# A change to a kernel

A Trainium2 kernel in Tile. Each change is traced through the code before it is run; then its result is given, and at the end why.

## The inputs

From the reference program:

~~~python
D_MODEL = 1024
BATCH = 1
SEQ = 256
DEPTH = 2
RET_HEADS = 4
RET_DK = 256
RET_DV = 512
RET_CHUNK = 128
ROPE_BASE = 10000.0
GN_EPS = 1e-5
NSA_HEADS = 16
NSA_KV_GROUPS = 2
NSA_HD = 64
CMP_LEN = 32
CMP_STRIDE = 16
CMP_HIDDEN = 256
SEL_BLOCK = 64
SEL_TOPK = 8
WINDOW = 512
NSA_Q_BLOCK = 64
FORCED_SCORE = 1e4
REL_BUCKETS = 32
REL_MAX_DIST = 128
FFN_HIDDEN = -(-8 * D_MODEL // (3 * 256)) * 256
EPS = 1e-6
NEG_INF = -1e30
SPLIT_SIZES = (RET_HEADS * RET_DK, RET_HEADS * RET_DK, RET_HEADS * RET_DV, RET_HEADS * RET_DV,
               NSA_HEADS * NSA_HD, 6 * NSA_KV_GROUPS * NSA_HD, 3 * NSA_HEADS, D_MODEL, D_MODEL)
C_IN = sum(SPLIT_SIZES)
CHUNK = 64
Q_BLOCK = 128
HEAD_DIM = 64
A_HEADS = 4
B_HEADS = 8
C_HEADS = 8
IDX_HEADS = 4
IDX_DIM = 64
TOPK_MAX = 256
N_BRANCHES = 3
D_FF = 4 * D_MODEL
PLE_DIM = 256
ROPE_THETA = 10000.0
A_QK = A_HEADS * 2 * HEAD_DIM
A_V = A_HEADS * 2 * HEAD_DIM
A_WIDTH = A_V
B_WIDTH = B_HEADS * HEAD_DIM
C_WIDTH = C_HEADS * HEAD_DIM
def setup_inputs(seed=0):
    out = dict(first_inputs(seed))
    for name, value in second_inputs(seed + 1).items():
        if name != "x":
            out[name + "_2"] = value
    return out
def setup_inputs(seed=0):
    import zlib
    import numpy as np
    out = dict(_drawn_inputs(seed))
    spreads = {}
    factors = {'norm_mix_g': 3.096,
     'cmp_pos_k': 8.0,
     'cmp_pos_v': 4.785,
     'norm_ffn_g': 3.227,
     'norm_final_g': 3.292,
     'a_q_norm_2': 2.772,
     'a_k_norm_2': 3.012,
     'a_lambda_2': 2.74,
     'c_q_norm_2': 8.0,
     'c_k_norm_2': 8.0,
     'idx_k_norm_2': 3.05,
     'ple_norm_2': 6.29}
    for name, (base, spread) in spreads.items():
        noise = np.random.default_rng([zlib.crc32(name.encode()), seed]).standard_normal(out[name].shape)
        drawn = base * np.exp(spread * noise) if base else spread * noise
        out[name] = __import__('jax').numpy.asarray(drawn.astype(out[name].dtype))
    for name, factor in factors.items():
        out[name] = (out[name] * factor).astype(out[name].dtype)
    return out
~~~

## The kernel

This version passes the check below. Parts that the changes do not touch are left out, as marked.

~~~python
import math
from contextlib import ExitStack
import numpy as np
import concourse.bass as bass
import concourse.tile as tile
from concourse import mybir
from concourse._compat import with_exitstack
F32 = mybir.dt.float32
F32R = mybir.dt.float32r
I32 = mybir.dt.int32
AF = mybir.ActivationFunctionType
OP = mybir.AluOpType
# ... lines 13 to 21 left out
def _const_arrays():
# ... lines 23 to 49 left out
    pack(2, [("chunkm", cm), ("strict", sb),
# ... lines 51 to 62 left out
NB_RAW, NB_HI, NB_U, NB_Z, NB_W, NB_S = 4, 5, 20, 6, 8, 24
# ... lines 64 to 69 left out
def tile_kernel(ctx: ExitStack, tc: tile.TileContext, A: dict, out: bass.AP, dbg=None):
# ... lines 71 to 75 left out
    st = ctx.enter_context(tc.tile_pool(name="stream", bufs=1))
# ... lines 77 to 80 left out
    def u(shape, dt=F32):
        return up.tile(shape, dt, name="u", tag="u", bufs=NB_U)
    def zt(shape, dt=F32):
        return up.tile(shape, dt, name="z", tag="z", bufs=NB_Z)
    def w2(shape, dt=F32):
        return up.tile(shape, dt, name="w", tag="w", bufs=NB_W)
# ... lines 87 to 110 left out
    def act(o, i, func, bias=0.0, scale=1.0, accum_out=None):
        nc.scalar.activation(o, i, func, bias=bias, scale=scale, accum_out=accum_out)
# ... lines 113 to 116 left out
        use("A", ns, [o, accum_out], [i, bias, scale])
    def copy_a(o, i, scale=1.0):
        act(o, i, AF.Copy, scale=scale)
    def vec(outs, ins, n=None):
        use("V", (n or width(outs[0])) / 0.96 + 70, outs, ins)
    def tt(out, in0, in1, op):
        nc.vector.tensor_tensor(out=out, in0=in0, in1=in1, op=op)
        vec([out], [in0, in1])
# ... lines 125 to 129 left out
        vec([o], [i, s1, s2])
    def stt(out, in0, scalar, in1, op0, op1):
        nc.vector.scalar_tensor_tensor(out=out, in0=in0, scalar=scalar, in1=in1, op0=op0, op1=op1)
        vec([out], [in0, scalar, in1])
    def copy_v(o, i):
        nc.vector.tensor_copy(o, i)
        vec([o], [i])
    def add_max(o, a, b, m, init):
        nc.vector.tensor_tensor_reduce(out=o, in0=a, in1=b, op0=OP.add, op1=OP.min, scale=-1.0, scalar=init,
                                       accum_out=m)
        vec([o, m], [a, b, init])
    def sum_x(o, i):
        nc.vector.tensor_reduce(out=o, in_=i, axis=AX.X, op=OP.add)
        vec([o], [i], width(i))
    def recip(o, i):
        nc.vector.reciprocal(o, i)
        vec([o], [i], 8 * width(o))
    def mm(o, lhsT, rhs, start, stop):
        nc.tensor.matmul(o, lhsT, rhs, start=start, stop=stop, skip_group_check=True)
        n = width(rhs)
        if rhs.dtype == F32R:
            ns = n / 2.4 * (1 if n >= 256 else 4)
        else:
            ns = n / 0.6 * (0.5 if width(lhsT) == 64 else 1)
        use("P", ns, [o], [lhsT, rhs])
    cts = {}
    def consts(pool, group):
        cts[group] = pool.tile(list(CONSTS[f"const_{group}"].shape), F32, name=f"const{group}")
        nc.sync.dma_start(cts[group], A[f"const_{group}"])
    def C(name):
        g, o, n = CW[name]
        return cts[g][:, o:o + n]
    mhalf = cp.tile([128, 16], F32, name="mhalf")
    nc.vector.memset(mhalf, -0.5)
    def power(o, i, n):
        nc.gpsimd.tensor_tensor(o, i, mhalf[:, :n], op=OP.pow)
        use("G", 100 + 190 * n, [o], [i])
    def transpose(o, i):
# ... lines 168 to 174 stand in the diff
    def split(src, hi, lo, scale=1.0):
        copy_a(hi, src, scale)
        lo_of(lo, src, hi, scale)
    def stack(src, scale=1.0):
        q = u([128, 4, 256], F32R)
        v = q.rearrange("p (c e) n -> p c e n", e=2)
        for e in range(2):
            s, o = slice(64 * e, 64 * e + 64), slice(64 - 64 * e, 128 - 64 * e)
            copy_a(v[s, :, e, :], src[s], scale)
# ... lines 184 to 198 stand in the diff
            self.width, self.first, self.active, self.queue = 2, [], [], []
        def add(self, g, front=False):
            (self.first if front else self.queue).append([g, 0.0])
        def fill(self):
            while len(self.active) < self.width and self.queue:
                self.active.append(self.queue.pop(0))
        def advance(self, g):
            step[0] = 0.0
            try:
                idle = next(g[0])
                g[1] = eng["P"] + 0.5 if idle else max(step[0], eng["P"]) + MARGIN
                return not idle
            except StopIteration:
                (self.first if g in self.first else self.active).remove(g)
                self.fill()
                return True
        def pump(self):
            self.fill()
            p0 = eng["P"]
            while eng["P"] - p0 < PUMP_PE and max(eng["V"], eng["A"]) < eng["P"] + BACKLOG:
                done = False
                for g in self.first + self.active:
                    if g[1] <= eng["P"]:
                        done = self.advance(g) or done
                if not done:
                    return
        def finish(self):
            self.until(lambda: not (self.first or self.active or self.queue))
        def until(self, cond):
            self.fill()
            waiting = []
            while not cond():
                due = [g for g in self.first + self.active if g not in waiting]
                if not due:
                    assert self.queue
                    self.active.append(self.queue.pop(0))
                    waiting = []
# ... lines 236 to 249 left out
    def load(spec):
        w2d, r0, nk, c0, c, runs, stride, raw_only = spec
# ... lines 252 to 259 left out
        hi = st.tile([128, nk, runs * c], F32R, name="whi", tag="whi", bufs=NB_HI)
        lo = st.tile([128, nk, runs * c], F32R, name="wlo", tag="wlo", bufs=NB_HI)
        done_at[key(raw)] = arrival()
        done_at[key(hi)] = done_at[key(lo)] = 0.0
        split(raw, hi, lo)
        raw_free.append(done_at[key(lo)])
        return hi, lo
# ... lines 267 to 287 left out
    def spec(w2d, r0, nk, c0, c, runs=1, stride=0, raw_only=False):
        return (w2d, r0, nk, c0, c, runs, stride, raw_only)
    class Act:
        def __init__(self, nkt, alloc=u):
            self.hi, self.lo = [], []
            for i in range((nkt + 3) // 4):
                self.hi.append(alloc([128, 4, 256], F32R))
                self.lo.append(alloc([128, 4, 256], F32R))
        def H(self, k):
            return self.hi[k // 4][:, k % 4, :]
        def L(self, k):
            return self.lo[k // 4][:, k % 4, :]
    S = {}
    def proj_T(w2d, c0, ncols, x, nkt, evac, r0=0, runs=1, stride=0):
        cw = 256 // runs
        for ci, c in enumerate(range(0, ncols, cw)):
            box = {}
            for k0 in range(0, nkt, 4):
                nk = min(4, nkt - k0)
                def fn(pc, ci=ci, k0=k0, nk=nk, box=box):
                    if k0 == 0:
                        box["b"] = bank([128, 2, 256])
                    hi, lo = pc
                    xx = S[x]
                    for k in range(nk):
                        kk = k0 + k
                        for ct in range(2):
                            cs = slice(128 * ct, 128 * ct + 128)
                            wh, wl = hi[:, k, cs], lo[:, k, cs]
# ... lines 317 to 323 left out
    def part_N(acc, xx, kk, nkt, t, pc, k, first):
        hi, lo = pc
        s = slice(128 * t, 128 * t + 128)
        mm(acc, xx.H(kk)[:, s], hi[:, k, :], first, False)
        mm(acc, xx.H(kk)[:, s], lo[:, k, :], False, False)
        mm(acc, xx.L(kk)[:, s], hi[:, k, :], False, kk == nkt - 1)
    def proj_N(w2d, c0, c, x, nkt, evac, runs=1, stride=0, tmajor=False, between=None):
# ... lines 331 to 349 left out
        if tmajor:
            for j, (k0, nk) in enumerate(ks):
                items.append(Item(lambda pc, a=(j, k0, nk), src=items[held[j]]: fn(src.pc, *a, (1,)), None, held[j]))
# ... lines 353 to 365 left out
    class Down:
# ... lines 367 to 369 left out
        def part(self, k, f, pc, kk, t, c, cs):
            if self.acc is None:
                self.acc = [[bank([128, 512]) for _ in range(2)] for _ in range(2)]
            hi, lo = pc
            s = slice(128 * t, 128 * t + 128)
            o = self.acc[t][c]
            mm(o, f.H(k)[:, s], hi[:, kk, cs], k == 0, False)
            mm(o, f.H(k)[:, s], lo[:, kk, cs], False, False)
            mm(o, f.L(k)[:, s], hi[:, kk, cs], False, k == self.n - 1)
        def bulk(self, ks, f):
            for k in ks:
                def fn(pc, k=k):
                    for t in range(2):
                        for c in range(2):
                            self.part(k, S[f], pc, 0, t, c, slice(512 * c, 512 * c + 512))
                items.append(Item(fn, spec(self.w, 128 * k, 1, 0, 1024)))
        def ends(self, f, norm):
            k0 = self.n - self.tail
            whole = slice(0, 512)
# ... lines 389 to 398 left out
            for t in range(2):
                for i, j in enumerate(pairs):
# ... lines 401 to 406 left out
                    else:
                        items.append(Item(lambda pc, fn=fn, src=items[held[i]]: fn(src.pc), None, held[i]))
# ... lines 409 to 412 left out
    def bcast_row(q, tile_ap, src_ap, n):
        q.dma_start(tile_ap, bass.AP(tensor=src_ap.tensor, offset=src_ap.offset, ap=[[0, 128], [1, n]]))
    class Norm:
        def __init__(self, row, dst):
            self.g = u([128, D])
            bcast_row(nc.sync, self.g, row, D)
# ... lines 419 to 421 left out
        def half(self, t, c):
            sq = w2([128, 512])
            act(sq, x[:, t, 512 * c:512 * c + 512], AF.Square, scale=1.0 / 32.0, accum_out=self.ss[t][:, c:c + 1])
        def scale(self, t):
# ... lines 426 to 428 left out
            for c in range(2):
                cs = slice(512 * c, 512 * c + 512)
                self.xn[t, c] = x[:, t, cs] if self.dst is None else w2([128, 512])
                stt(out=self.xn[t, c], in0=x[:, t, cs], scalar=r, in1=self.g[:, cs], op0=OP.mult, op1=OP.mult)
        def turn(self, t):
            s_ = slice(128 * t, 128 * t + 128)
            for c in range(2):
# ... lines 436 to 438 left out
                split(b, self.dst.hi[c][:, :, s_], self.dst.lo[c][:, :, s_])
        def add(self, t, c, acc):
            cs = slice(512 * c, 512 * c + 512)
            tt(out=x[:, t, cs], in0=x[:, t, cs], in1=acc, op=OP.add)
            self.half(t, c)
            if c:
                self.scale(t)
# ... lines 446 to 461 left out
    def dump(name, src):
        if name in dbg:
            nc.sync.dma_start(dbg[name], src)
    def open_pool(key):
        def f():
            S[key + "_cm"] = tc.tile_pool(name=key, bufs=1)
            S["bp"] = S[key + "_cm"].__enter__()
# ... lines 469 to 476 left out
    def block1_constants():
        bp = S["bp"]
        consts(bp, 1)
        S["KH"] = [bp.tile([128, 528], F32R, name=f"kh{g}") for g in range(2)]
        S["KL"] = [bp.tile([128, 528], F32R, name=f"kl{g}") for g in range(2)]
        S["bd"] = dr.tile([128, 16, 256], F32, name="bd")
        S["biasc"] = bp.tile([128, 2, 16, 16], F32, name="biasc")
        bg.add(make_bias())
    def make_bias():
        bp = S["bp"]
# ... lines 487 to 509 left out
        for g in range(2):
# ... lines 511 to 519 left out
            for j, rv in enumerate(rvs):
# ... lines 521 to 523 left out
                copy_a(bq, b)
# ... lines 525 to 537 left out
    def block1_layer(i):
        w = A["w_in"][i]
        kvf, flags = {}, set()
        R = {}
        def setup():
            bp = S["bp"]
            R["vnat"] = bp.tile([128, 2, 256], F32, name="vnat")
            R["gates"] = bp.tile([128, 2, 48], F32, name="gates")
            R["vblk"] = [bp.tile([64, 4, 64], F32, name=f"vblk{g}") for g in range(2)]
            R["pn"] = []
            for j, nm in enumerate(("cmp_pos_k", "cmp_pos_v")):
                pn = w2([32, 2, 64])
                for d in range(2):
                    nc.gpsimd.dma_start(pn[:, d, :], A[nm][i])
                R["pn"].append(pn)
            R["posT"] = bp.tile([128, 2, 32], F32, name="posT")
            R["wk"], R["wv"] = bp.tile([128, 2, 128], F32, name="wk"), bp.tile([128, 2, 64], F32, name="wv")
            for d in range(2):
                nc.gpsimd.dma_start(R["wk"][:, :, 64 * d:64 * d + 64], A["cmp_w2_k"][i].rearrange("(k p) d -> p k d", p=128))
            nc.gpsimd.dma_start(R["wv"], A["cmp_w2_v"][i].rearrange("(k p) d -> p k d", p=128))
        def pos_turn():
            b = bank([128, 2, 32])
            for j in range(2):
                transpose(b[:, j, :], R["pn"][j].rearrange("p d c -> p (d c)"))
            copy_v(R["posT"], b)
        def ev_values(t, acc):
            gates = R["gates"]
            copy_a(R["vnat"][:, t, :], acc[:, 128:384])
            act(gates[:, t, :], acc[:, 384:432], AF.Tanh, scale=0.5)
# ... lines 567 to 569 left out
        def ev_keys(ci, acc):
            for g in range(2):
                s = slice(64 * g, 64 * g + 64)
                for a in range(2):
                    kh, kl = (z[g][:, 272 * a:272 * a + 256].rearrange("p (b n) -> p b n", b=2) for z in (S["KH"], S["KL"]))
                    src = acc[s, :, 128 * a:128 * a + 128]
                    for d in range(2):
                        o = slice(64 * d, 64 * d + 64)
                        copy_a(kh[o], src)
                    for d in range(2):
                        o = slice(64 * d, 64 * d + 64)
                        lo_of(kl[o], src, kh[s], 1.0)
        def ev_cmp(ci, acc):
            for j in range(2):
                f = w2([128, 16, 32])
                nc.vector.memset(f, 0.0)
                for g in range(2):
                    s = slice(64 * g, 64 * g + 64)
                    src = acc[s, j, :].rearrange("p (n l r) -> p r l n", l=8, r=2)
                    pp = R["posT"][s, j, :].rearrange("p (l r) -> p r l", r=2)
                    for par in range(2):
                        o = slice(64 * par, 64 * par + 64)
                        for v in range(2):
                            tt(out=f[o, 8 * v:8 * v + 8, 16 * g:16 * g + 15], in0=src[:, par, :, v:v + 15],
                               in1=pp[:, par, 8 * v:8 * v + 8][:, :, None].to_broadcast([64, 8, 15]), op=OP.add)
# ... lines 595 to 609 left out
        def compress_end(j, b):
            if j == 0:
# ... lines 612 to 615 left out
                for k in range(2):
                    mm(b, R["wk"][:, k, :], gk[:, k, :], k == 0, k == 1)
                for g in range(2):
                    split(b[:, 16 * g:16 * g + 16], S["KH"][g][:, 256:272], S["KL"][g][:, 256:272])
            else:
# ... lines 621 to 623 left out
                for k in range(2):
                    copy_v(gv[:, k], gk[:, k, :, None, :].to_broadcast([128, 2, 4, 16]))
                yield
                b = bank([64, 2, 64])
                for g in range(2):
                    for k in range(2):
                        mm(b[:, g, :], gv[:, k, g].rearrange("p r n -> p (r n)"), R["wv"][:, k, :],
                           g == 0 and k == 0, g == 1 and k == 1)
                for g in range(2):
                    tt(out=R["vblk"][g], in0=b[:, g, None, :].to_broadcast([64, 4, 64]),
                       in1=C("vmask")[:64, :, None].to_broadcast([64, 4, 64]), op=OP.mult)
            flags.add(j)
            yield
        QS = {}
# ... lines 638 to 644 left out
        def nsa_head(qd, hh):
# ... lines 646 to 648 left out
            KH, KL, gates, vnat, vblk, biasc = S["KH"], S["KL"], R["gates"], R["vnat"], R["vblk"], S["biasc"]
            bias = S["bp"].tile([128, 256], F32, name="bias", bufs=4)
# ... lines 651 to 653 left out
            Z = zt([128, 800])
            nm, sm = small([128, 8]), small([128, 8])
            for t in (1, 0):
                lq = QS[qd][:, hh, 128 * t:128 * t + 128]
                S0 = bank([128, 272])
                mm(S0, lq, KH[g][:, :272], True, False)
                mm(S0, lq, KL[g][:, :272], False, True)
                if t == 1:
                    S1 = bank([128, 256])
                    mm(S1, lq, KH[g][:, 272:], True, False)
                    mm(S1, lq, KL[g][:, 272:], False, True)
                z0, n = 272 * t, 128 * (t + 1)
                bo = 128 if t == 0 else 0
                for br in range(2):
                    zb = z0 + n * br
                    m = nm[:, 4 * t + 1 + br:4 * t + 2 + br]
                    m0 = small([128, 1]) if t == 1 else m
                    add_max(Z[:, zb:zb + 128], S0[:, 128 * br:128 * br + 128], bias[:, bo:bo + 128], m0, 3e38)
                    if t == 1:
                        add_max(Z[:, zb + 128:zb + 256], S1[:, 128 * br:128 * br + 128], bias[:, 128:256], m, m0)
                    act(Z[:, zb:zb + n], Z[:, zb:zb + n], AF.Exp, scale=-1.0, bias=m,
                        accum_out=sm[:, 4 * t + 1 + br:4 * t + 2 + br])
                zb = z0 + 2 * n
                add_max(Z[:, zb:zb + 16], S0[:, 256:272], biasc[:, t, :, h], nm[:, 4 * t:4 * t + 1], 3e38)
                act(Z[:, zb:zb + 16], Z[:, zb:zb + 16], AF.Exp, scale=-1.0, bias=nm[:, 4 * t:4 * t + 1],
# ... lines 679 to 687 left out
            tt(out=r3, in0=r3, in1=gates[:, :, 3 * h:3 * h + 3], op=OP.mult)
            for t in range(2):
                z0, n = 272 * t, 128 * (t + 1)
                for br in range(2):
                    zb = z0 + n * br
                    rr = r[:, 4 * t + 1 + br:4 * t + 2 + br]
                    if t:
                        copy_a(Z[:, zb:zb + n], Z[:, zb:zb + n], rr)
                    else:
                        ts(Z[:, zb:zb + n], Z[:, zb:zb + n], rr, None, op0=OP.mult)
                ts(Q["Pc"][:, t, 16 * hh:16 * hh + 16], Z[:, z0 + 2 * n:z0 + 2 * n + 16], r[:, 4 * t:4 * t + 1],
# ... lines 699 to 702 left out
            for br in range(2):
                transpose(b[:, br, 0, :], Z[:, 128 * br:128 * br + 128])
                transpose(b[:, br, 1, :], Z[:, 272 + 256 * br:272 + 256 * br + 128])
            b1 = bank([128, 2, 128])
            for br in range(2):
                transpose(b1[:, br, :], Z[:, 400 + 256 * br:400 + 256 * br + 128])
            copy_a(PT[:, :512], b.rearrange("p a b n -> p (a b n)"))
# ... lines 710 to 715 left out
            O = Q["O"]
            e, c = hh % 2, hh // 2
            o = slice(64 * e, 64 * e + 64)
            for br in range(2):
                vs = slice(128 * br + 64 * g, 128 * br + 64 * g + 64)
# ... lines 721 to 735 left out
            split(O, onT.hi[k0 // 4][:, k0 % 4:k0 % 4 + 2, :], onT.lo[k0 // 4][:, k0 % 4:k0 % 4 + 2, :])
# ... lines 737 to 739 left out
        def rope_ev(store, h, then=None):
            def f(ci, acc):
                cos2, sin2 = (C(z)[:, None, :].to_broadcast([128, 2, 256]) for z in ("cosT", "sinT"))
                a, bb, o = w2([128, 2, 256]), w2([128, 2, 256]), w2([128, 2, 256])
                tt(out=a, in0=acc, in1=cos2, op=OP.mult)
                tt(out=bb, in0=acc, in1=sin2, op=OP.mult)
                tt(out=o[:, 0, :], in0=a[:, 0, :], in1=bb[:, 1, :], op=OP.subtract)
                tt(out=o[:, 1, :], in0=bb[:, 0, :], in1=a[:, 1, :], op=OP.add)
                q = u([128, 2, 2, 256], F32R)
                split(o, q[:, 0], q[:, 1])
# ... lines 750 to 753 left out
        def v_ev(h):
            def f(t, acc):
                if t == 0:
                    vr[h] = (u([128, 2, 512], F32R), u([128, 2, 512], F32R))
                split(acc, vr[h][0][:, t, :], vr[h][1][:, t, :])
                vr[h, t] = True
            return f
        def g_ev(h):
            def f(t, acc):
# ... lines 763 to 765 left out
                act(t_, acc, AF.Tanh, scale=0.5)
# ... lines 767 to 769 left out
        def retention(h):
# ... lines 771 to 775 left out
            for m in range(2):
                for j in range(2):
                    kh, kl = (k[:, z, j, 128 * m:128 * m + 128] for z in range(2))
                    mm(b[:, m, :], kh, q[:, 0, j, :], m == 0 and j == 0, False)
                    mm(b[:, m, :], kh, q[:, 1, j, :], False, False)
                    mm(b[:, m, :], kl, q[:, 0, j, :], False, m == 1 and j == 1)
            s = w2([128, 384])
            tt(out=s[:, :256], in0=b[:, 0, :], in1=decay[:, h, :], op=OP.mult)
            tt(out=s[:, 256:], in0=b[:, 1, 128:], in1=decay[:, h, :128], op=OP.mult)
            sh, sl = w2([128, 384], F32R), w2([128, 384], F32R)
            split(s, sh, sl)
# ... lines 787 to 789 left out
            vh, vl = vr[h]
            step[0] = done_at[key(vl)]
# ... lines 792 to 797 left out
            for n in range(2):
                O = bank([128, 512])
                ms = [(0, 128 * n)] + ([(1, 256)] if n else [])
                for j, (m, c) in enumerate(ms):
                    cs = slice(c, c + 128)
                    mm(O, sh[:, cs], vh[:, m, :], j == 0, False)
                    mm(O, sh[:, cs], vl[:, m, :], False, False)
                    mm(O, sl[:, cs], vh[:, m, :], False, j == len(ms) - 1)
# ... lines 806 to 818 left out
                act(y, O, AF.Identity, scale=rs, bias=nb)
                while (h, n) not in sg:
                    yield True
                tt(out=y, in0=y, in1=sg[h][:, n, :], op=OP.mult)
# ... lines 823 to 826 left out
                ns = slice(128 * n, 128 * n + 128)
                if h < 3:
                    copy_a(retT[h][:, :, ns], b)
                else:
                    split(b, ret[h][0][:, :, ns], ret[h][1][:, :, ns])
# ... lines 832 to 857 left out
        def ret_splits():
            for h in range(3):
# ... lines 860 to 862 left out
                split(retT.pop(h), *ret[h])
                kept["split", h] = True
# ... lines 865 to 871 left out
        def ev_ma(c):
            def f(ci, acc):
                ma[c] = w2([128, 2, 256])
                act(ma[c], acc, AF.Tanh, scale=0.5)
# ... lines 876 to 880 left out
        def ev_mb(ci, acc):
            act(part(G, ci), acc, AF.Tanh, scale=0.5)
        def ev_yn(c, acc):
            s = w2([128, 2, 256])
            stt(out=s, in0=half_of(G, c), scalar=1.0, in1=acc, op0=OP.add, op1=OP.mult)
            tt(out=s, in0=s, in1=half_of(M, c), op=OP.add)
            cs = slice(2 * (c % 2), 2 * (c % 2) + 2)
            m = S["mixT"]
            split(s, m.hi[c // 2][:, cs, :], m.lo[c // 2][:, cs, :], 0.5)
        do(lambda: bg.add(ret_splits(), True))
        do(lambda: S.update(ret=RetAct))
        for c in range(4):
            proj_T(w, 7984 + 256 * c, 256, "hT", 8, ev_ma(c))
            if c == 1:
                do(bg.until, lambda: all(z in kept for z in (("split", 0), ("split", 1), ("split", 2), ("ret", 3))))
# ... lines 896 to 919 left out
        def ev_ab(t, acc):
            s = w2([128, 256])
            act(s, acc[:, :256], AF.Silu)
            tt(out=s, in0=s, in1=acc[:, 256:], op=OP.mult)
# ... lines 924 to 927 left out
            def later():
# ... lines 929 to 932 left out
                tsl = slice(128 * t, 128 * t + 128)
                split(b, fs[:, 0, :, tsl], fs[:, 1, :, tsl])
                yield
            bg.add(later())
        def ev_a(ci, acc):
            R["s"] = w2([128, 2, 256])
            act(R["s"], acc, AF.Silu)
        def ev_b(c):
            def f(ci, acc):
                s = R["s"]
                tt(out=s, in0=s, in1=acc, op=OP.mult)
                fs = S["hid"].f[c] = u([128, 2, 2, 256], F32R)
                split(s, fs[:, 0], fs[:, 1])
# ... lines 946 to 962 left out
    def block2_constants():
        bp = S["bp"]
        consts(bp, 2)
        lat = C("later").rearrange("p (a k) -> p a k", a=2)
        S["later"] = bp.tile([128, 2, 128], F32R, name="later")
        copy_a(S["later"], lat)
        pi_ = bp.tile([128, 2], I32, name="posi")
        nc.gpsimd.dma_start(pi_, A["positions_2"].rearrange("b (t p) -> p (b t)", p=128))
        pf = bp.tile([128, 2], F32, name="posf")
        copy_v(pf, pi_)
        ang, kk, wr = (bp.tile([128, 2, 32], F32, name=f"ang{j}") for j in range(3))
        cosn, sinn, sneg = (bp.tile([128, 2, 32], F32, name=f"trig{j}") for j in range(3))
        for t in range(2):
            ts(ang[:, t, :], C("inv"), pf[:, t:t + 1], None, op0=OP.mult)
        ts(kk, ang, 1.0 / (2.0 * math.pi), None, op0=OP.mult)
        ts(kk, kk, 12582912.0, None, op0=OP.add)
        ts(kk, kk, -12582912.0, None, op0=OP.add)
        rest, parts = 2.0 * math.pi, []
        for _ in range(7):
            e = 2.0 ** (math.floor(math.log2(rest)) - 5)
            parts.append(math.floor(rest / e) * e)
            rest -= parts[-1]
        for c in parts:
            stt(out=ang, in0=kk, scalar=-c, in1=ang, op0=OP.mult, op1=OP.add)
        lim = 3.1415925
        ts(kk, ang, math.pi / 2, None, op0=OP.add)
        ts(wr, kk, math.pi, -2.0 * math.pi, op0=OP.is_gt, op1=OP.mult)
        tt(out=kk, in0=kk, in1=wr, op=OP.add)
        for a, o in ((ang, sinn), (kk, cosn)):
            ts(a, a, lim, -lim, op0=OP.min, op1=OP.max)
            act(o, a, AF.Sin)
        ts(sneg, sinn, -1.0, None, op0=OP.mult)
        S["trig"] = (cosn, sinn, sneg)
    def block2_layer(i):
        w = A["w_in_2"][i]
        lam_init = 0.8 - 0.6 * math.exp(-0.3 * i)
        R, QK, V, KI, G, ready = {}, {}, {}, {}, {n: {} for n in "abc"}, set()
        def setup():
            bp = S["bp"]
            cosn, sinn, sneg = S["trig"]
            gn = w2([128, 6, 64])
# ... lines 1004 to 1011 stand in the diff
            lam = bp.tile([128, 1], F32, name="lam")
            R.update(subl=subl, GC=GC, GS=GS, lam=lam)
            R["iw"] = bp.tile([128, 2, 4], F32, name="iwt")
            R["selb"] = [bp.tile([128, 128 * (t + 1)], F32, name=f"selb{t}") for t in range(2)]
            S["yT"] = {n: Act(4) for n in "abc"}
            S.update({"y" + n: S["yT"][n] for n in "abc"})
            def tables():
                for j in (0, 2):
                    ts(gn[:, j, :], gn[:, j, :], 0.125, None, op0=OP.mult)
                for dst, d0, g0, tr in ((GC, 0, 0, cosn), (GC, 32, 32, cosn), (GS, 0, 32, sneg), (GS, 32, 0, sinn)):
                    tt(out=dst[:, :, :, d0:d0 + 32],
                       in0=gn[:, :, g0:g0 + 32][:, :, None, :].to_broadcast([128, 6, 2, 32]),
                       in1=tr[:, None, :, :].to_broadcast([128, 6, 2, 32]), op=OP.mult)
                ts(subl, subl, 1.0 - lam_init, None, op0=OP.mult)
                lpp = w2([128, 2, 64])
                tt(out=lpp, in0=lp[:, 0::2, :], in1=lp[:, 1::2, :], op=OP.mult)
                ls = small([128, 2])
                sum_x(ls, lpp)
                act(ls, ls, AF.Exp)
                tt(out=lam, in0=ls[:, 0:1], in1=ls[:, 1:2], op=OP.subtract)
                ts(lam, lam, lam_init, None, op0=OP.add)
            R["tables"] = tables
        def rope(src, j, nh, norm_, dst):
            GC, GS = R["GC"], R["GS"]
            s3 = src.rearrange("p t (h d) -> p t h d", d=64)
            xn = s3
            if norm_:
                sq = w2([128, 2, nh, 64])
                act(sq, s3, AF.Square, scale=0.125)
                ss, r = small([128, 2, nh]), small([128, 2, nh])
                sum_x(ss, sq)
                ts(ss, ss, EPS, None, op0=OP.add)
                power(r.rearrange("p t h -> p (t h)"), ss.rearrange("p t h -> p (t h)"), 2 * nh)
                yield
                xn = w2([128, 2, nh, 64])
                tt(out=xn, in0=s3, in1=r[:, :, :, None].to_broadcast([128, 2, nh, 64]), op=OP.mult)
            sh = [128, 2, nh, 32]
            bb = w2([128, 2, nh, 64])
            tt(out=bb[:, :, :, :32], in0=xn[:, :, :, 32:], in1=GS[:, j, :, None, :32].to_broadcast(sh), op=OP.mult)
            tt(out=bb[:, :, :, 32:], in0=xn[:, :, :, :32], in1=GS[:, j, :, None, 32:].to_broadcast(sh), op=OP.mult)
            tt(out=dst, in0=xn, in1=GC[:, j, :, None, :].to_broadcast([128, 2, nh, 64]), op=OP.mult)
            tt(out=dst, in0=dst, in1=bb, op=OP.add)
# ... lines 1054 to 1069 left out
        def ev_v(name):
            def f(t, acc):
                if t == 0:
                    V[name] = S["bp"].tile([128, 2, 512], F32, name="V", bufs=2)
                copy_a(V[name][:, t, :], acc)
# ... lines 1075 to 1077 left out
        def ev_idx(t, acc):
            if t == 0:
                KI["raw"] = zt([128, 2, 324])
            copy_a(KI["raw"][:, t, :], acc)
            if t == 1:
                bg.add(select(KI["raw"]), True)
        def select(raw):
            R["tables"]()
# ... lines 1086 to 1092 left out
            copy_v(rd, r2.to_broadcast([128, 2, 2, 64]))
            ts(R["iw"], raw[:, :, 320:324], 0.5, None, op0=OP.mult)
# ... lines 1095 to 1099 left out
            split(b, kih, kil)
            yield
            for t in range(2):
                n = 128 * (t + 1)
                sc = zt([128, 256])
                for hp in range(2):
                    b = bank([128, 2, 256])
                    for e in range(2):
                        lq = iq[:, 2 * hp + e, 128 * t:128 * t + 128]
                        mm(b[:, e, :], lq, kih, e == 0, False)
                        mm(b[:, e, :], lq, kil, False, e == 1)
                    r = w2([128, 2, 256])
                    act(r, b, AF.Relu)
                    for e in range(2):
                        wh = R["iw"][:, t, 2 * hp + e:2 * hp + e + 1]
                        if hp == 0 and e == 0:
                            ts(sc[:, :n], r[:, e, :n], wh, None, op0=OP.mult)
                        else:
                            stt(out=sc[:, :n], in0=r[:, e, :n], scalar=wh, in1=sc[:, :n], op0=OP.mult, op1=OP.add)
                    yield
                tt(out=sc[:, :n], in0=sc[:, :n], in1=C("chunkm")[:, 256 - n:], op=OP.add)
                for rd in range(8):
                    m8 = small([128, 8])
                    nc.vector.max(out=m8, in_=sc[:, :n])
                    nc.vector.match_replace(out=sc[:, :n], in_to_replace=m8, in_values=sc[:, :n], imm_value=-3e38)
                    vec([sc], [], 2 * n + 70)
                    if rd % 4 == 3:
                        yield
                ts(R["selb"][t], sc[:, :n], -1e38, NEG, op0=OP.is_gt, op1=OP.mult)
                yield
            ready.add("sel")
        def transposes(z):
            b = bank([128, 384])
            for c in range(3):
                transpose(b[:, 128 * c:128 * c + 128], z[:, 128 * c:128 * c + 128])
            pt = w2([128, 384])
            copy_a(pt, b)
            return pt
        def wait(*names):
            while not all(n in ready for n in names):
                yield True
        turn, outs, kept = {}, {}, {}
        def in_turn(key, n):
            while turn.get(key, 0) != n:
                yield True
        def diff(ch, hh):
            yield from wait(("aq", ch), ("ak", ch), "av")
            q, (kh, kl) = QK["aq", ch], QK["ak", ch]
            chunkm = C("chunkm")
            h = 2 * ch + hh
            Z = zt([128, 2, 384])
            nm, sm = small([128, 4]), small([128, 4])
            for t in (1, 0):
                n, z0 = 128 * (t + 1), 128 * t
                b = bank([128, 2, 256])
# ... lines 1155 to 1161 stand in the diff
                    act(Z[:, c, z0:z0 + n], Z[:, c, z0:z0 + n], AF.Exp, scale=-1.0, bias=nm[:, j:j + 1],
                        accum_out=sm[:, j:j + 1])
            yield
            r = small([128, 4])
            recip(r, sm)
            ts(r[:, 1::2], r[:, 1::2], R["lam"], None, op0=OP.mult)
            for t in range(2):
                sg_ = slice(128 * t, 128 * t + 128 * (t + 1))
                copy_a(Z[:, 1, sg_], Z[:, 1, sg_], r[:, 2 * t + 1:2 * t + 2])
                stt(out=Z[:, 0, sg_], in0=Z[:, 0, sg_], scalar=r[:, 2 * t:2 * t + 1], in1=Z[:, 1, sg_],
                    op0=OP.mult, op1=OP.subtract)
            yield
            pt = transposes(Z[:, 0, :])
            yield
            yield from in_turn(("a", ch), hh)
            if hh == 0:
                outs["a", ch] = bank([128, 2, 2, 128])
            O = outs["a", ch]
            hs = slice(128 * h, 128 * h + 128)
            av = V["av"]
            mm(O[:, hh, 0, :], pt[:, :128], av[:, 0, hs], hh == 0, False)
            mm(O[:, hh, 1, :], pt[:, 128:256], av[:, 0, hs], False, False)
            mm(O[:, hh, 1, :], pt[:, 256:], av[:, 1, hs], False, hh == 1)
            turn["a", ch] = hh + 1
            if hh == 0:
                return
            O4 = O.rearrange("p h t d -> p (h t) d")
            sq = w2([128, 4, 128])
            act(sq, O4, AF.Square)
            ss, r = small([128, 4]), small([128, 4])
            sum_x(ss, sq)
            ts(ss, ss, 1.0 / 128, EPS, op0=OP.mult, op1=OP.add)
# ... lines 1194 to 1208 stand in the diff
            yield from wait(("bq", ch), ("bk", ch), "bv")
            kst, (qh, ql) = QK["bk", ch], QK["bq", ch]
            later, strict = S["later"], C("strict")
            z = zt([128, 2, 384])
# ... lines 1213 to 1222 stand in the diff
            act(L, z, AF.Abs)
            act(L, L, AF.Exp, scale=-1.0)
            act(L, L, AF.Ln, bias=1.0)
            yield
            stt(out=lb, in0=z, scalar=0.0, in1=L, op0=OP.min, op1=OP.subtract)
            stt(out=L, in0=z, scalar=0.0, in1=L, op0=OP.max, op1=OP.add)
            nh, nl = u([128, 2, 384], F32R), u([128, 2, 384], F32R)
            split(L, nh, nl)
            yield
            P0, P1 = bank([128, 2, 256]), bank([128, 2, 128])
            mm(P0, later[:, 0, :], nh[:, :, :256], True, False)
            mm(P0, later[:, 0, :], nl[:, :, :256], False, False)
            mm(P0[:, :, 128:], later[:, 1, :], nh[:, :, 256:], False, False)
            mm(P0[:, :, 128:], later[:, 1, :], nl[:, :, 256:], False, True)
            mm(P1, later[:, 0, :], nh[:, :, 256:], True, False)
            mm(P1, later[:, 0, :], nl[:, :, 256:], False, True)
            tt(out=lb[:, :, :256], in0=lb[:, :, :256], in1=P0, op=OP.subtract)
            tt(out=lb[:, :, 256:], in0=lb[:, :, 256:], in1=P1, op=OP.subtract)
            act(lb, lb, AF.Exp)
            yield
            yield from in_turn(("b", ch), pp)
            if pp == 0:
                outs["b", ch] = bank([128, 2, 256])
            O = outs["b", ch]
            for e in range(2):
                o = slice(64 * e, 64 * e + 64)
                hs = slice(256 * ch + 64 * (2 * pp + e), 256 * ch + 64 * (2 * pp + e) + 64)
                mm(O[o, pp, :], V["bv"][:, 0, hs], lb[:, e, :256], pp == 0, False)
                mm(O[o, pp, 128:], V["bv"][:, 1, hs], lb[:, e, 256:], False, pp == 1)
            turn["b", ch] = pp + 1
            if pp == 0:
                return
            cs = slice(2 * ch, 2 * ch + 2)
            yT = S["yT"]["b"]
            split(O, yT.hi[0][:, cs, :], yT.lo[0][:, cs, :])
            kept["b", ch] = True
            yield
        def dsa(ch, hh):
            yield from wait(("cq", ch), ("ck", ch), "cv", "sel")
            q, (kh, kl) = QK["cq", ch], QK["ck", ch]
# ... lines 1263 to 1272 stand in the diff
                act(Z[:, z0:z0 + n], Z[:, z0:z0 + n], AF.Exp, scale=-1.0, bias=nm[:, t:t + 1],
                    accum_out=sm[:, t:t + 1])
            yield
            r = small([128, 2])
            recip(r, sm)
            for t in range(2):
                sg_ = slice(128 * t, 128 * t + 128 * (t + 1))
                copy_a(Z[:, sg_], Z[:, sg_], r[:, t:t + 1])
            yield
            pt = transposes(Z)
            yield
            yield from in_turn(("c", ch), hh)
            if hh == 0:
                outs["c", ch] = bank([128, 2, 256])
            O = outs["c", ch]
            e, c = hh % 2, hh // 2
            o = slice(64 * e, 64 * e + 64)
            hs = slice(256 * ch + 64 * hh, 256 * ch + 64 * hh + 64)
            mm(O[o, c, :], V["cv"][:, 0, hs], pt[:, :256], c == 0, False)
            mm(O[o, c, 128:], V["cv"][:, 1, hs], pt[:, 256:], False, c == 1)
            turn["c", ch] = hh + 1
            if hh < 3:
                return
            cs = slice(2 * ch, 2 * ch + 2)
            yT = S["yT"]["c"]
            split(O, yT.hi[0][:, cs, :], yT.lo[0][:, cs, :])
            kept["c", ch] = True
            yield
        def ev_b(name, ch, q):
            def f(ci, acc):
                QK[name, ch] = dup(acc, 0.125) if q else stack(acc)
                ready.add((name, ch))
            return f
        M = {}
        def part(o, c):
            if c % 2 == 0:
                o[c // 2] = u([128, 4, 256])
# ... lines 1310 to 1312 left out
        def ev_gates(b, raw):
            def f(c, acc):
                if raw:
                    copy_a(part(G[b], c), acc)
                else:
                    act(part(G[b], c), acc, AF.Tanh, scale=0.5)
            return f
        def tanh_gates():
            for j in range(2):
                act(G["b"][j], G["b"][j], AF.Tanh, scale=0.5)
        def ev_br(b):
            def f(c, acc):
                m = part(M, c) if b == "b" else w2([128, 2, 256])
                stt(out=m, in0=half_of(G[b], c), scalar=1.0, in1=acc, op0=OP.add, op1=OP.mult)
                if b == "c":
                    tt(out=half_of(M, c), in0=half_of(M, c), in1=m, op=OP.add)
                if b == "a":
                    tt(out=m, in0=half_of(M, c), in1=m, op=OP.add)
                    if c == 0:
                        S["mixT"] = Act(8)
                    cs = slice(2 * (c % 2), 2 * (c % 2) + 2)
                    mt = S["mixT"]
                    split(m, mt.hi[c // 2][:, cs, :], mt.lo[c // 2][:, cs, :], 0.5)
# ... lines 1336 to 1346 left out
        for ch in range(2):
            proj_T(w, 1536 + 256 * ch, 256, "hT", 8, ev_b("bq", ch, True))
            proj_T(w, 2048 + 256 * ch, 256, "hT", 8, ev_b("bk", ch, False))
            for pp in range(2):
                do(lambda ch=ch, pp=pp: bg.add(stick(ch, pp)))
# ... lines 1352 to 1387 left out
        def ev_up01(t, acc):
            r = w2([128, 512])
            act(r, acc, AF.Relu)
            tt(out=r, in0=r, in1=r, op=OP.mult)
# ... lines 1392 to 1396 left out
            def later():
# ... lines 1398 to 1401 left out
                tsl = slice(128 * t, 128 * t + 128)
                for c in range(2):
                    split(b[:, 2 * c:2 * c + 2, :], f[c][:, 0, :, tsl], f[c][:, 1, :, tsl])
                yield
            bg.add(later())
        def ev_up(c):
            def f(ci, acc):
                r = w2([128, 2, 256])
                act(r, acc, AF.Relu)
                tt(out=r, in0=r, in1=r, op=OP.mult)
                fs = S["hid"].f[c] = u([128, 2, 2, 256], F32R)
                split(r, fs[:, 0], fs[:, 1])
# ... lines 1414 to 1431 left out
        for c in range(2):
            pp = {}
            def ev_pp(t, acc, pp=pp):
                pp[t] = acc
            def ev_pg(t, acc, c=c, pp=pp):
                cs = slice(512 * c, 512 * c + 512)
                g = w2([128, 512])
                act(g, acc, AF.Tanh, scale=0.5)
                stt(out=g, in0=g, scalar=1.0, in1=pp[t], op0=OP.add, op1=OP.mult)
                stt(out=x[:, t, cs], in0=g, scalar=0.5, in1=x[:, t, cs], op0=OP.mult, op1=OP.add)
                if last:
                    nc.sync.dma_start(xout[:, t, cs], x[:, t, cs])
                else:
                    norm().half(t, c)
                    if c:
                        norm().scale(t)
# ... lines 1448 to 1457 left out
    def p_turn(i):
# ... lines 1459 to 1465 left out
        def g():
# ... lines 1467 to 1472 left out
            split(b, pT[:, 0], pT[:, 1])
# ... lines 1474 to 1478 left out
    def start():
        for t in range(2):
            for c in range(2):
                norm().half(t, c)
            norm().scale(t)
# ... lines 1484 to 1499 left out
_INS = ['x', 'norm_mix_g', 'w_in', 'cmp_pos_k', 'cmp_pos_v', 'cmp_w1_k', 'cmp_w2_k', 'cmp_w1_v', 'cmp_w2_v',
        'w_o_ret', 'w_o_nsa', 'w_out', 'norm_ffn_g', 'w_ffn_in', 'w_ffn_out', 'rel_bias', 'norm_final_g', 'p_2',
        'positions_2', 'attn_norm_2', 'w_in_2', 'a_q_norm_2', 'a_k_norm_2', 'a_lambda_2', 'a_subln_2', 'c_q_norm_2',
# ... lines 1503 to 1519 left out
~~~

## The check

Each version is built for the chip and then run in the instruction-level simulator with its race detector on. The run must end, and the outputs must be finite and agree with the reference within bounds. A version can fail by a data race, a semaphore race, a deadlock, NaN or inf, wrong values, a read of memory that it has not written, or a refusal by the build. The simulator fills memory that was never written with NaN and refuses most reads of bytes that still belong to an earlier tile. Tile gives a tile its slot at its first write; tiles of one tag take their slots in the order in which the code first writes them, while other ready work may be reordered; a deadlock over slots is found when the kernel is built. The race detector takes semaphore waits and drains, with what follows from them, as order. Queue order serves between TensorE's matmuls and transposes, except in the row-tile case below; on another engine it does not order a compute instruction's write after an earlier compute instruction's read, whatever the distance. It also counts as data races, when nothing orders them, two engines on one PSUM bank and 32-partition quadrant, reads included; two matmuls from different row tiles of one tiling mode into one bank and quadrant; and two Pool instructions in which different Q7 cores both read or both write the same 16 partitions, the cores being counted from each operand's start partition. A wait on an engine's compute instruction covers its earlier compute instructions. Most reads of SBUF or PSUM bytes last written under another tensor's name are refused, padding included.

## Change 1, to the kernel above

~~~diff
--- before.py
+++ after.py
@@ -168,7 +168,7 @@
         nc.tensor.transpose(o, i, C("ident")[:i.shape[0], :i.shape[0]])
         use("P", 109, [o], [i])
     def lo_of(o, src, hi, scale):
-        if scale == 1.0:
+        if isinstance(scale, float) and scale == 1.0:
             tt(out=o, in0=src, in1=hi.bitcast(F32), op=OP.subtract)
         else:
             stt(out=o, in0=src, scalar=scale, in1=hi.bitcast(F32), op0=OP.mult, op1=OP.subtract)
@@ -184,15 +184,13 @@
             lo_of(v[o, :, e, :], src[s], v[s, :, e, :], scale)
         return q
     def dup(src, scale=1.0):
-        kh, kl = u([128, 4, 256], F32R), u([128, 4, 256], F32R)
+        kh, kn, kl = u([128, 4, 256], F32R), w2([128, 2, 256], F32R), u([128, 2, 256], F32R)
+        split(src, kn, kl, scale)
         vh = kh.rearrange("p (c e) n -> p c e n", e=2)
-        vl = kl.rearrange("p (c e) n -> p c e n", e=2)
         for e in range(2):
             s, o = slice(64 * e, 64 * e + 64), slice(64 - 64 * e, 128 - 64 * e)
             for d in (s, o):
-                copy_a(vh[d, :, e, :], src[s], scale)
-            for d in (s, o):
-                lo_of(vl[d, :, e, :], src[s], vh[s, :, e, :], scale)
+                copy_a(vh[d, :, e, :], kn[s].bitcast(F32))
         return kh, kl
     class Beside:
         def __init__(self):
@@ -1004,8 +1002,8 @@
             for j, nm in enumerate(("a_q_norm_2", "a_k_norm_2", "c_q_norm_2", "c_k_norm_2", "idx_k_norm_2")):
                 bcast_row(nc.gpsimd, gn[:, j, :], A[nm][i], 64)
             nc.vector.memset(gn[:, 5, :], 0.125)
-            subl = bp.tile([128, 128], F32, name="subl")
-            bcast_row(nc.gpsimd, subl, A["a_subln_2"][i], 128)
+            subl = bp.tile([128, 1], F32, name="subl")
+            nc.gpsimd.dma_start(subl, A["a_subln_2"][i].rearrange("(d one) -> d one", one=1))
             lp = w2([128, 4, 64])
             bcast_row(nc.gpsimd, lp.rearrange("p a d -> p (a d)"), A["a_lambda_2"][i], 256)
             GC, GS = bp.tile([128, 6, 2, 64], F32, name="GC"), bp.tile([128, 6, 2, 64], F32, name="GS")
@@ -1155,7 +1153,7 @@
                 for c in range(2):
                     lq = q[:, 2 * hh + c, 128 * t:128 * t + 128]
                     mm(b[:, c, :], lq, kh[:, 2 * hh + c, :], c == 0, False)
-                    mm(b[:, c, :], lq, kl[:, 2 * hh + c, :], False, c == 1)
+                    mm(b[:, c, :], lq[64 * c:64 * c + 64], kl[64 * c:64 * c + 64, hh, :], False, c == 1)
                 for c in range(2):
                     j = 2 * t + c
                     add_max(Z[:, c, z0:z0 + n], b[:, c, :n], chunkm[:, 256 - n:], nm[:, j:j + 1], 3e38)
@@ -1194,15 +1192,15 @@
             power(r, ss, 4)
             yield
             y = w2([128, 4, 128])
-            tt(out=y, in0=O4, in1=r[:, :, None].to_broadcast([128, 4, 128]), op=OP.mult)
-            tt(out=y, in0=y, in1=R["subl"][:, None, :].to_broadcast([128, 4, 128]), op=OP.mult)
+            for j in range(4):
+                copy_a(y[:, j, :], O4[:, j, :], r[:, j:j + 1])
             yield
             b = bank([128, 4, 128])
             for c in range(4):
                 transpose(b[:, c, :], y[:, c, :])
             cs = slice(2 * ch, 2 * ch + 2)
             yT = S["yT"]["a"]
-            split(b.rearrange("p (h t) n -> p h (t n)", h=2), yT.hi[0][:, cs, :], yT.lo[0][:, cs, :])
+            split(b.rearrange("p (h t) n -> p h (t n)", h=2), yT.hi[0][:, cs, :], yT.lo[0][:, cs, :], R["subl"])
             kept["a", ch] = True
             yield
         def stick(ch, pp):
@@ -1213,10 +1211,11 @@
             for e in range(2):
                 hh = 2 * pp + e
                 b = bank([128, 2, 256])
+                eh = slice(64 * e, 64 * e + 64)
                 for m in range(2):
                     lk = kst[:, hh, 128 * m:128 * m + 128]
                     mm(b[:, m, :], lk, qh[:, hh, :], m == 0, False)
-                    mm(b[:, m, :], lk, ql[:, hh, :], False, m == 1)
+                    mm(b[:, m, :], lk[eh], ql[eh, pp, :], False, m == 1)
                 tt(out=z[:, e, :256], in0=b[:, 0, :], in1=strict, op=OP.add)
                 tt(out=z[:, e, 256:], in0=b[:, 1, 128:], in1=strict[:, :128], op=OP.add)
             L, lb = zt([128, 2, 384]), zt([128, 2, 384])
@@ -1263,10 +1262,11 @@
             Z = w2([128, 384])
             nm, sm = small([128, 2]), small([128, 2])
             b = bank([128, 2, 256])
+            eh = slice(64 * (hh % 2), 64 * (hh % 2) + 64)
             for t in range(2):
                 lq = q[:, hh, 128 * t:128 * t + 128]
                 mm(b[:, t, :], lq, kh[:, hh, :], t == 0, False)
-                mm(b[:, t, :], lq, kl[:, hh, :], False, t == 1)
+                mm(b[:, t, :], lq[eh], kl[eh, hh // 2, :], False, t == 1)
             for t in (1, 0):
                 n, z0 = 128 * (t + 1), 128 * t
                 add_max(Z[:, z0:z0 + n], b[:, t, :n], R["selb"][t], nm[:, t:t + 1], 3e38)
~~~

### Trace

1. The hunks, in order.
- `lo_of`: the test gains `isinstance(scale, float)`, so an AP scale goes to `stt`.
- `dup`: `kh` stays `u([128,4,256])`. `kl` shrinks to `u([128,2,256])`. `kn` is a new tile of tag "w". `split(src, kn, kl, scale)` replaces the duplicated `lo_of`, and `kh` is copied from `kn`.
- `setup`: `subl` becomes `[128,1]`, loaded by a gpsimd DMA.
- `diff` scores: the lo matmul takes `lq[64c:64c+64]` and `kl[64c:64c+64, hh, :]` into bank `b`, so K=64.
- `diff` end: four `copy_a` from PSUM `O4` with a pointer scale `r[:, j:j+1]`. `subl` becomes the scale of `split`.
- `stick`: the lo matmul takes `lk[eh]` and `ql[eh, pp, :]` into `b`.
- `dsa`: the lo matmul takes `lq[eh]` and `kl[eh, hh // 2, :]` into `b`.

2. `lo_of`. The float scales 1.0, 0.5 and 0.125 take the same branches as before. With `R["subl"]` the call is `stt(in0=b view, scalar=subl, in1=hi)`. It has one PSUM tensor input, an SBUF tensor input from partition 0, and an fp32 `[128,1]` SBUF pointer from partition 0. This is legal for VectorE.

3. Who writes what in `dup`? `src` is `[128,2,256]`. Partition half e and chunk c hold head 2c+e.
- `split` writes all of `kn` with `copy_a` and all of `kl` with `lo_of`.
- The loop runs e=0 with d = 0:64 and then 64:128, and writes `vh[:, :, 0, :]` from `kn[0:64]`. e=1 writes `vh[:, :, 1, :]` from `kn[64:128]`. All of `kh` is written.
- `kn` is already rounded to float32r, so the second copy leaves its values as they are.
- The removed `lo_of` lines also ran on VectorE after the ACT copies. The remaining reads are on tracked tiles, and Tile draws those waits.
- `kn` is read only inside `dup`, so it holds one of 8 "w" slots briefly. Its 2 KiB equals `w2([128,2,256])`, and the number of "u" tiles is unchanged. The callers of `dup` for ak/ck (lines 1054 to 1069) are left out.

4. Does dropping half the lo matmul change the values? `stack` writes the hi part on half `s` and the lo part on half `o` of `v[:, :, e, :]`. The first matmul over 128 rows gives qh·kh + ql·kh. The old second matmul gave qh·kl + ql·kl, and the new one uses rows `s` only and gives qh·kl. The lost term ql·kl is the product of two residuals. `part_N` drops the same term, and its size is second order in the rounding error.

5. Indices.
- `diff`, head index 2hh+c: its hi half is 64c:64c+64, and `kl[64c:.., hh]` is head 2hh+c. For hh=1, c=1 this is `q[:,3]` rows 64:128 with `kl[64:128,1]`, which is head 3.
- `stick`, hh=2pp+e: `lk[eh]` is the hi part of head hh and `ql[eh, pp]` is the lo part of head 2pp+e.
- `dsa`: hh=0 gives 0:64 and chunk 0, hh=1 gives 64:128 and chunk 0, hh=3 gives 64:128 and chunk 1.
- `lhsT` and `rhs` start on the same partition in every case, so the row position matches both operands.

6. Row tiles in `diff`. `b = bank([128, 2, 256])` is 512 fp32 per partition, 2 KiB, which is one bank. The TensorE page of the Trainium skill, "TensorE: Matmul & The Clock Gate", says the row of the tile position comes from where the operands start in SBUF. For t=1 (the first trip), hh=0, the queue is:
- M1: `b[:,0,:]`, K=128, start.
- M2: `b[:,0,:]`, K=64, operands at partitions 0:64, row tile 0.
- M3: `b[:,1,:]`, K=128.
- M4: `b[:,1,:]`, K=64, operands at partitions 64:128, row tile 64.

M2 and M4 share the 64-row tiling mode, sit in different row tiles, and both write 128 output partitions, so all four quadrants of the same bank. The Trainium skill's "PSUM — Partial Sum Buffer" states that different row tiles may not access one bank at the same time, that software must synchronise them, and that disjoint columns of a bank × quadrant still collide.

7. Does anything order M2 before M4?
- M3 lies between them, but only queue order links M2 to M3 and M3 to M4. The check says queue order does not serve across row tiles and counts such a pair as a race.
- Tile gives two TensorE instructions on one tile queue order only.
- No other engine touches `b` between them: the `add_max` reads come in the next `for c` loop, after M4.
- The semaphore waits that M3 and M4 could carry are on the producers of `q`, `kh` and `kl`. Those producers ran in `dup` and `stack` before `ready` was set, so they follow from no instruction later than M1.
- No drain or `yield` stands inside the `for c` loop.

The pair is therefore unordered on every trip, for t=1 and t=0 and for every ch and hh.

8. One doubt remains. A detector might take the full-array M3 as a mode switch that separates the two. The stated rule names only the pair, the tiling mode, the bank and the quadrant, and all four conditions hold here.

9. The same question in `stick`. `b` is allocated inside `for e`, and `eh` is fixed for both m. Bank e=0 receives K=64 writes from row tile 0 only, and bank e=1 from row tile 64 only. Could the e=1 tile reuse a bank written from the other row tile? Only after release, which waits for the VectorE `tt` reads of `b`, and those waited on the matmuls. That semaphore chain orders them.

10. In `dsa`, `eh` depends on hh alone and `b` belongs to one hh, so each bank sees one row tile. Reuse goes through the `add_max` readers. This place is clean.

11. Written bits in `diff`. M1 clears the bank's bits and writes columns 0:256, and M2 adds. M3 finds columns 256:512 clear and overwrites, and M4 adds. The sums are right if the order holds.

12. The end of `diff`.
- `O4` is read by `act(sq, O4, AF.Square)` and by four `copy_a`, all on ScalarE. `r` comes from `power` through a tracked tile. A Copy with a pointer scale is an activation with a `[128,1]` fp32 operand, which ScalarE takes.
- After `transpose`, the partition is d, so `subl[d]` is the right per-partition factor. `ts(subl, subl, 1.0 - lam_init, ...)` works on `[128,1]`.
- `subl` is written by its DMA and scaled in `tables()`, which `select` calls. The rope of aq needs `GC` from the same call.
- In `split`, hi = round(b·subl) on ScalarE and lo = b·subl − hi on VectorE. `lo_of` reads `hi`, so it waits for the ACT read of the bank.

13. Weighing. The indices, the values, the coverage of `kn`, `kl` and `kh`, and the moved `subl` all close. `stick` and `dsa` keep one row tile per bank. The fault is in `diff`: M2 (rows 0:64) and M4 (rows 64:128) write one bank and the same quadrants with no wait between them, on every schedule, from the first `diff` call. A build refusal of the K=64 float32r matmul at row 64 would come earlier, but the Trainium skill does not say such a matmul is refused. The forecast is a data race between row tiles on the PSUM bank `b`.

Verdict before the run: it fails with a data race (chance of passing: 14 in 100).

### Result

The version failed with a data race.

~~~text
PsumBankConflict: PSUM bank conflict (core 0): PE WRITE(b_15637) and the earlier PE WRITE(b_15637) both use PSUM bank 2, partitions 0-31, and nothing orders them: the earlier instruction is PE instruction #9425 and engine PE is only synchronized with PE instructions through #9391. PSUM collision: two Tensor Engine matmuls from different row tiles (stationary operands at SBUF partitions 0 and 64, tiling mode 64x128) write the same PSUM bank quadrant (partitions 0-127 and 0-127) without ordering. The PE array runs different row tiles of one tiling mode concurrently; on trn2 this is NRT error 1004 (PSUM_COLLISION) at 4 or more fp32 columns per matmul and silently wrong sums at 1-2 columns.
Prior Instruction I-15639 :  PE Matmult out=[dt.float32@b_15637_set:[[512, 128], [1, 256]]] in=[dt.float32r@u_15489_set:[[512, 64], [1, 256]], dt.float32r@u_15350_set+128:[[1024, 64], [1, 128]]] start_tensor_calc=False stop_tensor_calc=False tile_size=(64, 128) tile_position=(0, 0) 
Current Instruction I-15641 :  PE Matmult out=[dt.float32@b_15637_set+256:[[512, 128], [1, 256]]] in=[dt.float32r@u_15489_set+32768:[[512, 64], [1, 256]], dt.float32r@u_15350_set+65920:[[1024, 64], [1, 128]]] start_tensor_calc=False stop_tensor_calc=True tile_size=(64, 128) tile_position=(64, 0)  update:S[PE_49]+=4
~~~

## Trying a fix

Steps 6 and 7 found it: `I-15639` is M2 (K=64, tile_position (0, 0), columns 0:256) and `I-15641` is M4 (tile_position (64, 0), offset +256), both on `b_15637`, bank 2. A repair must keep each bank to one row tile, as steps 9 and 10 show for `stick` and `dsa`.

~~~diff
--- before.py
+++ after.py
@@ -1148,14 +1148,14 @@
             Z = zt([128, 2, 384])
             nm, sm = small([128, 4]), small([128, 4])
-            for t in (1, 0):
-                n, z0 = 128 * (t + 1), 128 * t
+            for c in range(2):
                 b = bank([128, 2, 256])
-                for c in range(2):
+                for t in range(2):
                     lq = q[:, 2 * hh + c, 128 * t:128 * t + 128]
-                    mm(b[:, c, :], lq, kh[:, 2 * hh + c, :], c == 0, False)
-                    mm(b[:, c, :], lq[64 * c:64 * c + 64], kl[64 * c:64 * c + 64, hh, :], False, c == 1)
-                for c in range(2):
+                    mm(b[:, t, :], lq, kh[:, 2 * hh + c, :], t == 0, False)
+                    mm(b[:, t, :], lq[64 * c:64 * c + 64], kl[64 * c:64 * c + 64, hh, :], False, t == 1)
+                for t in (1, 0):
+                    n, z0 = 128 * (t + 1), 128 * t
                     j = 2 * t + c
-                    add_max(Z[:, c, z0:z0 + n], b[:, c, :n], chunkm[:, 256 - n:], nm[:, j:j + 1], 3e38)
+                    add_max(Z[:, c, z0:z0 + n], b[:, t, :n], chunkm[:, 256 - n:], nm[:, j:j + 1], 3e38)
                     act(Z[:, c, z0:z0 + n], Z[:, c, z0:z0 + n], AF.Exp, scale=-1.0, bias=nm[:, j:j + 1],
                         accum_out=sm[:, j:j + 1])
~~~

Each bank now belongs to one c, so its K=64 writes come from one row tile. A bank's next user waits for both `add_max` reads, which follow every matmul there. The count stays at two banks per call, one live at a time, and the first matmul still clears the bits. `Z`, `nm` and `sm` keep their indices. The risk is a later fault in `stick`, `dsa` or the new `subl` path that the first stop hid; it looks small. Chance of passing: 86 in 100.

The patched version passed the check.

The run confirms that one row tile per score bank closes the conflict, and that no other fault followed in the simulator; the patched version was not run on a chip. The patch cures the fault, adds no wait between the two K=64 matmuls, keeps all of the change, and needs no mending elsewhere in the printed code. The words "A repair must keep each bank to one row tile" are too strict: a semaphore wait between the matmuls of the two row tiles would also order them. The words "one live at a time" are not shown: the body of `bank` is left out, and no printed line makes the second score bank wait for the release of the first.

## Why change 1 failed

The rule comes from the Trainium skill, "PSUM — Partial Sum Buffer": different row tiles must not access one bank and quadrant at once, and software must synchronise them. Before the change the lo matmul used all 128 rows, so queue order sufficed. By that page a chip raises error 1004 when such writes overlap at 4 or more columns, and these have 256; an overlap across the full-row matmul between them was not run on a chip.

The trace in hindsight. Steps 6 and 7 decided it and hold. The result settles the doubt of step 8: the full-row matmul between the pair does not count as order for the detector. It also settles step 13: the build accepted the K=64 float32r matmul at row 64. The patched version keeps `stick` and `dsa` as changed, which agrees with steps 9 and 10 in the simulator. Steps 3, 5 and 7 relied on left-out lines for the callers of `dup` and `stack`, and step 12 for the rope of aq.

To carry over. When a change slices a matmul's operands to fewer partitions, list the row tiles of all such matmuls that write one PSUM bank and 32-partition quadrant. If two of them lie in different row tiles of one tiling mode with no semaphore wait or drain between them, the check does not take queue order as enough, even with a full-row matmul in between.
